# A change to a kernel

A Trainium2 kernel in raw Bass for eight cores. Each change is traced through the code before it is run; then its result is given, and at the end why.

## The inputs

From the reference program:

~~~python
D_MODEL = 1024
BATCH = 8
SEQ = 2048
DEPTH = 1
DEC_BATCH = 128
DEC_SEQ = 8
PAST_LEN = 16384
PAGE_SIZE = 128
RET_HEADS = 4
RET_DK = D_MODEL // RET_HEADS
RET_DV = D_MODEL // RET_HEADS
RET_WIDTH = RET_HEADS * RET_DV
RET_CHUNK = 128
ROPE_BASE = 10000.0
CONV_DIM = D_MODEL
CONV_WIDTH = 3
MEM_LEN = 256
MEM_HEADS = 4
MEM_HEAD_DIM = D_MODEL // MEM_HEADS
MEM_WIDTH = MEM_HEADS * MEM_HEAD_DIM
N_BRANCH = 3
EPS = 1e-6
IN_SIZES = (RET_HEADS * RET_DK, RET_HEADS * RET_DK, RET_WIDTH, RET_WIDTH,
            CONV_DIM, CONV_DIM, CONV_DIM, CONV_DIM,
            MEM_WIDTH, MEM_WIDTH, N_BRANCH * D_MODEL)
IN_TOTAL = sum(IN_SIZES)
kernel_name = 'hybrid_retention_shortconv_memxattn_step'
def setup_inputs(seed: int = 0) -> dict:
    key = jax.random.key(seed)
    ks = jax.random.split(key, 24)
    f32 = jnp.float32
    nrm = lambda k, s, sc: jax.random.normal(k, s, f32) * sc
    return {
        'x_prompt': nrm(ks[0], (BATCH, SEQ, D_MODEL), 1.0),
        'x_sample': nrm(ks[1], (DEC_BATCH, DEC_SEQ, D_MODEL), 1.0),
        'state_ret': nrm(ks[2], (DEPTH, DEC_BATCH, RET_HEADS, RET_DK, RET_DV), 0.5),
        'state_conv': nrm(ks[3], (DEPTH, DEC_BATCH, CONV_WIDTH - 1, CONV_DIM), 1.0),
        'cache_mem_k': nrm(ks[4], (DEPTH, DEC_BATCH, MEM_LEN, MEM_HEADS, MEM_HEAD_DIM), 1.0),
        'cache_mem_v': nrm(ks[5], (DEPTH, DEC_BATCH, MEM_LEN, MEM_HEADS, MEM_HEAD_DIM), 1.0),
        'mem_prompt': nrm(ks[6], (BATCH, MEM_LEN, D_MODEL), 1.0),
        'norm_g': 1.0 + nrm(ks[7], (DEPTH, D_MODEL), 0.02),
        'w_in': nrm(ks[8], (DEPTH, D_MODEL, IN_TOTAL), D_MODEL ** -0.5),
        'b_gate': nrm(ks[9], (DEPTH, N_BRANCH * D_MODEL), 0.02),
        'ret_norm_g': 1.0 + nrm(ks[10], (DEPTH, RET_HEADS, RET_DV), 0.02),
        'conv_w': nrm(ks[11], (DEPTH, CONV_WIDTH, CONV_DIM), CONV_WIDTH ** -0.5),
        'conv_b': nrm(ks[12], (DEPTH, CONV_DIM), 0.02),
        'w_ret_o': nrm(ks[13], (DEPTH, RET_WIDTH, D_MODEL), RET_WIDTH ** -0.5),
        'w_conv_o': nrm(ks[14], (DEPTH, CONV_DIM, D_MODEL), CONV_DIM ** -0.5),
        'w_mem_o': nrm(ks[15], (DEPTH, MEM_WIDTH, D_MODEL), MEM_WIDTH ** -0.5),
        'w_out': nrm(ks[16], (DEPTH, D_MODEL, D_MODEL), D_MODEL ** -0.5),
        'mem_norm_g': 1.0 + nrm(ks[17], (DEPTH, D_MODEL), 0.02),
        'w_mem_kv': nrm(ks[18], (DEPTH, D_MODEL, 2 * MEM_WIDTH), D_MODEL ** -0.5),
        'final_norm_g': 1.0 + nrm(ks[19], (D_MODEL,), 0.02),
    }
~~~

## The kernel

This version passes the check below. Parts that the changes do not touch are left out, as marked.

~~~python
import contextlib
import numpy as np
import concourse.bass as bass
import concourse.mybir as mybir
from concourse.bass_utils import run_bass_kernel_spmd
F32 = mybir.dt.float32
BF16 = mybir.dt.bfloat16
AF = mybir.ActivationFunctionType
ALU = mybir.AluOpType
AX = mybir.AxisListType
NCORES = 8
D = 1024
LP = 2048
NB = 16
LS = 8
NS = NB * LS
NT = LP + NS
NTILE = NT // 128
PAST = 16384
EPS = 1e-6
RC2 = 256
GROUPS = [(0, 512), (512, 512), (1024, 512), (1536, 512), (2048, 128)]
COMPUTE = ('pe', 'act', 'dve', 'pool')
ENGS = ('pe', 'act', 'dve', 'pool', 'sp')
class Buf:
    __slots__ = ('name', 'last_w', 'reads', 'excl')
    def __init__(self, name='', excl=False):
        self.name = name
        self.last_w = None
        self.reads = []
        self.excl = excl
class Op:
    __slots__ = ('eng', 'idx', 'fn', 'waits', 'signal', 'sem', 'val', 'is_dma', 'signo', 'tag')
    def __init__(self, eng, idx, fn, is_dma):
        self.eng = eng
        self.idx = idx
        self.fn = fn
        self.waits = []
        self.signal = False
        self.sem = None
        self.val = 0
        self.is_dma = is_dma
        self.signo = 0
def _flat(x):
    out = []
    for i in x:
        if isinstance(i, (list, tuple)):
            out.extend(_flat(i))
        else:
            out.append(i)
    return out
class Plan:
    def __init__(self):
        self.streams = {e: [] for e in ENGS}
        self.waited = {e: {} for e in ENGS}
        self.waited_dma = {e: {} for e in ENGS}
        self.dma_counts = {}
        self.out_sems = set()
        self.disabled = False
        self.tag = 'init'
    def _dep(self, ev, d, kind):
# ... lines 62 to 78 left out
        ev.waits.append(d)
    def op(self, eng, fn, reads=(), writes=(), dma_sem=None, is_out=False):
        reads = _flat(reads)
        writes = _flat(writes)
        st = self.streams[eng]
        ev = Op(eng, len(st), fn, dma_sem is not None)
        ev.tag = self.tag
        if self.disabled:
            return ev
        best = {}
        def cand(d, kind):
            key = ('d', d.sem) if d.is_dma else ('e', d.eng, kind == 'war')
            cur = best.get(key)
            if cur is None or (d.val > cur[0].val if d.is_dma else d.idx > cur[0].idx):
                best[key] = (d, kind)
        for b in reads:
            if b.last_w is not None:
                cand(b.last_w, 'raw')
            if b.excl:
                for r in b.reads:
                    cand(r, 'war')
        for b in writes:
            if b.last_w is not None:
                cand(b.last_w, 'waw')
            for r in b.reads:
                cand(r, 'war')
        for (d, kind) in best.values():
            self._dep(ev, d, kind)
        for b in reads:
            if not ev.is_dma:
                b.reads = [r for r in b.reads if r.is_dma or r.eng != ev.eng]
            b.reads.append(ev)
        for b in writes:
            b.last_w = ev
            b.reads = []
        if dma_sem is not None:
            v = self.dma_counts.get(dma_sem, 0) + 16
            self.dma_counts[dma_sem] = v
            ev.sem = dma_sem
            ev.val = v
            if is_out:
                self.out_sems.add(dma_sem)
        st.append(ev)
        return ev
    def emit(self, nc):
# ... lines 124 to 130 left out
        with contextlib.ExitStack() as es:
            esem = {e: es.enter_context(nc.semaphore('c_' + e)) for e in COMPUTE}
            dsem = {k: es.enter_context(nc.semaphore('d_%s' % (k,))) for k in self.dma_counts}
# ... lines 134 to 153 left out
def _consts():
    half = 128
    inv = (np.float32(10000.0) ** (-(np.arange(half, dtype=np.float32)) / np.float32(half))).astype(np.float32)
    pos = np.concatenate([np.arange(LP, dtype=np.float32),
                          np.tile(PAST + np.arange(LS, dtype=np.float32), NB)]).astype(np.float32)
# ... lines 159 to 162 left out
    def dec(C):
        idx = np.arange(C, dtype=np.float32)
        diff = idx[:, None] - idx[None, :]
        inner = np.where(diff[None] >= 0, np.exp(lg[:, None, None] * np.maximum(diff, 0.0)[None]), 0.0)
        inner = inner.astype(np.float32)
        qd = np.exp(lg[None, :] * (idx[:, None] + 1.0)).astype(np.float32)
        kd = np.exp(lg[None, :] * (C - 1.0 - idx[:, None])).astype(np.float32)
        cd = np.exp(lg * C).astype(np.float32)
        return inner, qd, kd, cd
# ... lines 172 to 216 left out
def _pack_weights(ws):
    blocks = _wblocks()
    wb = np.empty((len(blocks), 128, 8, 512), dtype=np.float32)
    for i, blk in enumerate(blocks):
        for (name, c0, n, off) in blk:
            part = ws[name][:, c0:c0 + n].reshape(8, 128, n).transpose(1, 0, 2)
            if i < 8:
                wb[i].reshape(128, 4, 8, 128)[:, off // 128] = part
            else:
                wb[i, :, :, off:off + n] = part
    return wb.reshape(len(blocks), 128, 4096)
def build_nc(stop=99, dbg=0):
    consts, CDX, CDS = _consts()
    nc = bass.Bass("TRN2", target_bir_lowering=False)
    def din(name, shape):
        return nc.dram_tensor(name, list(shape), F32, kind="ExternalInput").ap()
    def dout(name, shape):
        return nc.dram_tensor(name, list(shape), F32, kind="ExternalOutput").ap()
# ... lines 235 to 249 left out
    P = Plan()
    with contextlib.ExitStack() as es:
        def sb(name, shape, dt=F32):
            return es.enter_context(nc.sbuf_tensor(name, list(shape), dt))
        def psb(name, shape, dt=F32):
            return es.enter_context(nc.psum_tensor(name, list(shape), dt))
# ... lines 256 to 258 left out
        B_hTt = [[Buf('hTa'), Buf('hTb')] for _ in range(NTILE)]
# ... lines 260 to 263 left out
        NSLOT = 4
# ... lines 265 to 267 left out
        qms = sb("qms", [128, 1024], BF16); pms = sb("pms", [128, 1024], BF16)
        B_mx = Buf('maskX'); B_qx = Buf('qdecX')
# ... lines 270 to 279 left out
        psf = [psb("psf%d" % i, [128, 512], F32) for i in range(6)]
        psh = [psb("psh%d" % i, [128, 1024], BF16) for i in range(2)]
        B_psf = [Buf('psf%d' % i, True) for i in range(6)]
        B_psh = [Buf('psh%d' % i, True) for i in range(2)]
        free_f = list(range(6))
        free_h = list(range(2))
        def falloc():
            return free_f.pop(0)
        def ffree(i):
            free_f.append(i)
        def halloc():
            return free_h.pop(0)
        def hfree(i):
            free_h.append(i)
        class Arena:
            def __init__(self, t, n, rs):
                self.t = t
                self.rs = rs
                self.bufs = [Buf('ar') for _ in range((n + rs - 1) // rs)]
            def view(self, off, size, parts=128):
                return self.t[0:parts, off:off + size], self.bufs[off // self.rs:(off + size - 1) // self.rs + 1]
        AF_N = 4096
        AH_N = 8192
# ... lines 303 to 309 left out
        ssb = sb("ssb", [128, 64])
        stat_i = [0]
        def stat():
            i = stat_i[0] % 8
            stat_i[0] += 1
            return i
# ... lines 316 to 319 left out
        NTF = 4
# ... lines 321 to 327 left out
        def tfa():
            i = tf_i[0] % tf_n[0]
            tf_i[0] += 1
            return i
        NTH = 4
# ... lines 333 to 335 left out
        def tha():
            i = th_i[0] % NTH
            th_i[0] += 1
            return i
        def sl(g):
            return slice(GROUPS[g][0], GROUPS[g][0] + GROUPS[g][1])
        def ld(dst, src, sem, extra=()):
            P.op('sp', lambda e: e.dma_start(out=dst, in_=src), writes=[B_c] + list(extra), dma_sem=sem)
        P.op('pool', lambda e: e.memset(ones[:], 1.0), writes=[B_c])
        P.op('pool', lambda e: e.memset(mhalf[:], -0.5), writes=[B_c])
        P.op('pool', lambda e: e.memset(epsb[:], EPS), writes=[B_c])
        P.op('pool', lambda e: e.memset(epsb4[:], 4.0 * EPS), writes=[B_c])
        B_id = Buf('ident')
        RC = [B_c]
        blocks = _wblocks()
        wstate = {'issued': 0, 'next': 0}
        def wissue(upto, after=()):
            while wstate['issued'] < min(upto, len(blocks)):
                i = wstate['issued']
                s = i % NSLOT
                assert i > 0
                P.op('pool', lambda e, i=i, s=s: e.dma_start(out=wsl[s][:].rearrange("p k n -> p (k n)"), in_=wb[i]),
                     reads=list(after), writes=[B_w[s]], dma_sem='w%d' % s)
                wstate['issued'] += 1
        def wquarter(q, after=()):
            P.op('pool', lambda e: e.dma_start(out=wsl[0][:].rearrange("p k n -> p (k n)")[:, q * 1024:(q + 1) * 1024],
                                               in_=wb[0][:, q * 1024:(q + 1) * 1024]),
                 reads=list(after), writes=[B_w[0][q]], dma_sem='w0q%d' % q)
        def wget():
            i = wstate['next']
            wstate['next'] += 1
            assert i < wstate['done'] + NSLOT
            wissue(i + 1)
            s = i % NSLOT
            return wsl[s], B_w[s]
        def wdone():
            wstate['done'] += 1
            wissue(wstate['done'] + NSLOT)
        wstate['done'] = 0
        def mm(out, lhsT, rhs, start, stop, reads, wbuf):
            P.op('pe', lambda e: e.matmul(out, lhsT=lhsT, rhs=rhs, start=start, stop=stop), reads=reads, writes=[wbuf])
        def tr(out, in_, ident, reads, wbuf):
            P.op('pe', lambda e: e.transpose(out=out, in_=in_, identity=ident), reads=reads + [B_id], writes=[wbuf])
        def rstd_of(sumsq_ap, out_ap, n, bufs, pre=1.0):
            s = 1.0 / (pre * pre)
            P.op('act', lambda e: e.activation(out=out_ap, in_=sumsq_ap, func=AF.Sqrt, bias=epsb[:, 0:1], scale=s / n),
                 reads=bufs + RC, writes=bufs)
            P.op('dve', lambda e: e.reciprocal(out=out_ap, in_=out_ap), reads=bufs, writes=bufs)
        def norm_tile(src_ap, g_tile, gbuf, xi, nparts=128):
            st = stat()
            sa = ssb[:, st * 4:st * 4 + 1]
            sb_ = ssb[:, st * 4 + 1:st * 4 + 2]
            P.op('act', lambda e: e.activation(out=hb[xi][:], in_=xbuf[xi][:], func=AF.Square, accum_out=sa),
                 reads=[B_x[xi]], writes=[B_hb[xi], B_st[st]])
            rstd_of(sa, sb_, D, [B_st[st]])
            P.op('dve', lambda e: e.scalar_tensor_tensor(out=hb[xi][:], in0=xbuf[xi][:], scalar=sb_, in1=g_tile[:],
                                                         op0=ALU.mult, op1=ALU.mult),
                 reads=[B_x[xi], B_st[st], gbuf], writes=[B_hb[xi]])
        def transpose8(xi, dst3, dbufs, dbufs2=None):
            hi = halloc()
            for k in range(8):
                tr(psh[hi][:, k * 128:(k + 1) * 128], hb[xi][:, k * 128:(k + 1) * 128], idb[:], [B_hb[xi]], B_psh[hi])
            src3 = psh[hi][:].rearrange("p (k t) -> p k t", k=8)
            P.op('act', lambda e: e.copy(out=dst3[:, 0:4, :], in_=src3[:, 0:4, :]), reads=[B_psh[hi]], writes=dbufs)
            P.op('dve', lambda e: e.tensor_copy(out=dst3[:, 4:8, :], in_=src3[:, 4:8, :]), reads=[B_psh[hi]],
                 writes=dbufs if dbufs2 is None else dbufs2)
            hfree(hi)
        if stop < 2:
            P.disabled = True
        def xtile_src(t):
            return xp[t * 128:(t + 1) * 128, :] if t < 16 else xs
        P.tag = 'p2'
        NXR = 6
        for i in range(4):
            _v, _b = arF.view(i * 1024, 1024); xbuf.append(_v); B_x.append(_b)
            _v, _b = arH.view(i * 1024, 1024); hb.append(_v); B_hb.append(_b)
        mflat = mgd[:].rearrange("p k t -> p (k t)")
        xr = [mflat[:, i * 2048:(i + 1) * 2048].bitcast(F32) for i in range(6)]
        hr = [mflat[:, 12288 + i * 1024:12288 + (i + 1) * 1024] for i in range(5)]
        B_xr = [Buf('xr') for _ in xr]; B_hr = [Buf('hr') for _ in hr]
        B_scr0 = B_xr + B_hr
        x0 = {'ld': 0, 'n': 0, 'm': 0, 't': 0}
        def x_load(after=()):
            t = x0['ld']
            if t < NTILE:
                x0['ld'] += 1
                P.op('sp', lambda e: e.dma_start(out=xr[t % 6], in_=xtile_src(t)), reads=list(after), writes=[B_xr[t % 6]], dma_sem='x%d' % (t % 6))
        def x_sq():
            t = x0['n']
            x0['n'] += 1
            c = 32 + t
            sa = ssb[:, c:c + 1]
            P.op('act', lambda e: e.activation(out=hr[t % 5], in_=xr[t % 6], func=AF.Square, scale=1.0 / 32, accum_out=sa),
                 reads=[B_xr[t % 6]], writes=[B_hr[t % 5], B_xs[t]])
            P.op('pool', lambda e: e.tensor_scalar(out=sa, in0=sa, scalar1=EPS, scalar2=None, op0=ALU.add), reads=[B_xs[t]], writes=[B_xs[t]])
            P.op('pool', lambda e: e.tensor_tensor(out=sa, in0=sa, in1=mhalf[:, 0:1], op=ALU.pow), reads=[B_xs[t]] + RC, writes=[B_xs[t]])
        def x_mul():
            t = x0['m']
            x0['m'] += 1
            sa = ssb[:, 32 + t:33 + t]
            P.op('dve', lambda e: e.scalar_tensor_tensor(out=hr[t % 5], in0=xr[t % 6], scalar=sa, in1=gaux[:], op0=ALU.mult, op1=ALU.mult),
                 reads=[B_xr[t % 6], B_xs[t], B_gaux], writes=[B_hr[t % 5]])
            if t == 1:
                for _ in range(4):
                    x_load(after=[B_xs[2]])
            elif t > 1:
                x_load()
        def x_tr():
            t = x0['t']
            x0['t'] += 1
            hi = halloc()
            for k in range(8):
                tr(psh[hi][:, k * 128:(k + 1) * 128], hr[t % 5][:, k * 128:(k + 1) * 128], idb[:], [B_hr[t % 5]], B_psh[hi])
            src3 = psh[hi][:].rearrange("p (k t) -> p k t", k=8)
            dst3 = hT[:, :, t * 128:(t + 1) * 128]
            P.op('dve', lambda e: e.tensor_copy(out=dst3[:, 0:5, :], in_=src3[:, 0:5, :]), reads=[B_psh[hi]], writes=[B_hTt[t][0]])
            P.op('act', lambda e: e.copy(out=dst3[:, 5:8, :], in_=src3[:, 5:8, :]), reads=[B_psh[hi]], writes=[B_hTt[t][1]])
            hfree(hi)
        B_xs = [Buf('xs') for _ in range(NTILE)]
        B_k = Buf('svec'); B_k2 = Buf('qdecS')
        P.op('act', lambda e: e.activation(out=ssb[:, 60:61], in_=epsb[:, 0:1], func=AF.Square), reads=[B_c], writes=[Buf('dummy')])
        x_load()
        idv = tf[5][:, 0:128]
        P.op('sp', lambda e: e.dma_start(out=idv, in_=c_ident), writes=[B_tf[5]], dma_sem='c1')
        x_load()
        P.op('sp', lambda e: e.dma_start(out=gaux[:], in_=norm_g.partition_broadcast(128)), writes=[B_gaux], dma_sem='gaux')
        x_load()
        x_load()
        P.op('sp', lambda e: e.dma_start(out=svec[:], in_=svec_in), writes=[B_k], dma_sem='c2')
        P.op('dve', lambda e: e.tensor_copy(out=idb[:], in_=idv), reads=[B_tf[5]], writes=[B_id])
        W4 = [w[:].rearrange("p k n -> p (k n)").rearrange("p (q k c) -> p q k c", q=4, k=8) for w in wsl]
        def tile_mm(f, q, t):
            c0 = (t % 4) * 128
            for k in range(8):
                mm(psf[f][:, c0:c0 + 128], W4[0][:, q, k, :], hT[:, k, t * 128:(t + 1) * 128], k == 0, k == 7, [B_hTt[t], B_w[0][q]], B_psf[f])
        wquarter(0, after=[B_xr[0]])
        x_sq()
        wquarter(2)
        x_sq()
        wquarter(1)
        x_mul()
        x_sq()
        wquarter(3)
        x_mul()
        x_sq()
        fu0 = falloc()
        x_tr()
        tile_mm(fu0, 0, 0)
        x_mul()
        x_tr()
        tile_mm(fu0, 0, 1)
        x_mul()
        x_tr()
        tile_mm(fu0, 0, 2)
        x_tr()
        tile_mm(fu0, 0, 3)
        P.op('dve', lambda e: e.tensor_scalar(out=hbg[:], in0=bg, scalar1=0.5, scalar2=None, op0=ALU.mult),
             reads=[B_k], writes=[B_k])
        RC = RC + [B_k]
        RCq = RC + [B_k2]
        def project_items(bidx, first, hook=None):
            for j in range(4):
                W, BW = wget()
                for c2 in range(2):
                    fc = j * 2 + c2
                    for g in range(5):
                        P.tag = 'proj%d' % bidx
                        n = GROUPS[g][1]
                        fg = falloc()
                        for k in range(8):
                            mm(psf[fg][:, 0:n], W[:, k, 256 + c2 * 128:256 + (c2 + 1) * 128], hT[:, k, sl(g)], k == 0, k == 7,
                               [B_hT, BW], B_psf[fg])
                        fy = falloc()
                        for k in range(8):
                            mm(psf[fy][:, 0:n], W[:, k, c2 * 128:(c2 + 1) * 128], ob[:, k, sl(g)], k == 0, k == 7,
                               [B_ob[k][g], BW], B_psf[fy])
                        ti = tfa()
                        bcol = bidx * 8 + fc
                        P.op('act', lambda e, fg=fg, ti=ti, n=n, bcol=bcol: e.activation(
                            out=tf[ti][:, 0:n], in_=psf[fg][:, 0:n], func=AF.Tanh, bias=hbg[:, bcol:bcol + 1], scale=0.5),
                            reads=[B_psf[fg]] + RC, writes=[B_tf[ti]])
                        ffree(fg)
                        if first:
                            P.op('dve', lambda e, fy=fy, ti=ti, n=n, fc=fc, g=g: e.scalar_tensor_tensor(
                                out=mgd[:, fc, sl(g)], in0=tf[ti][:, 0:n], scalar=1.0, in1=psf[fy][:, 0:n],
                                op0=ALU.add, op1=ALU.mult),
                                reads=[B_tf[ti], B_psf[fy]], writes=[B_mg[fc][g]] + B_scr0)
                        else:
                            t2 = tfa()
                            P.op('dve', lambda e, fy=fy, ti=ti, t2=t2, n=n: e.scalar_tensor_tensor(
                                out=tf[t2][:, 0:n], in0=tf[ti][:, 0:n], scalar=1.0, in1=psf[fy][:, 0:n],
                                op0=ALU.add, op1=ALU.mult),
                                reads=[B_tf[ti], B_psf[fy]], writes=[B_tf[t2]])
                            P.op('pool', lambda e, t2=t2, n=n, fc=fc, g=g: e.tensor_tensor(
                                out=mgd[:, fc, sl(g)], in0=tf[t2][:, 0:n], in1=mgd[:, fc, sl(g)], op=ALU.add),
                                reads=[B_tf[t2], B_mg[fc][g]], writes=[B_mg[fc][g]])
                        ffree(fy)
                        if c2 == 1 and g == 4:
                            wdone()
                            if hook is not None:
                                hook(j)
                        yield fc, g
        def pull(it, n):
            for _ in range(n):
                if next(it, None) is None:
                    return
        def project_branch(bidx, first, hook=None):
            pull(project_items(bidx, first, hook), 99)
        if stop < 3:
            P.disabled = True
        tf_n[0] = NTF + 6
        scT, BL_scT = arF.view(0, 256)
# ... lines 548 to 559 left out
        def mem_norm(t):
# ... lines 561 to 571 left out
            P.op('dve', lambda e: e.tensor_scalar(out=sa, in0=sa, scalar1=1.0 / D, scalar2=EPS, op0=ALU.mult, op1=ALU.add),
                 reads=[B_st[st]], writes=[B_st[st]])
            P.op('pool', lambda e: e.tensor_tensor(out=sa, in0=sa, in1=mhalf[:, 0:1], op=ALU.pow), reads=[B_st[st]] + RC, writes=[B_st[st]])
            P.op('dve', lambda e: e.scalar_tensor_tensor(out=memb[t], in0=memx[t], scalar=sa, in1=gaux[:], op0=ALU.mult, op1=ALU.mult),
                 reads=B_memx[t] + [B_st[st], B_gaux], writes=B_memb[t])
        def mem_norm_t(t):
            hi = halloc()
            for k in range(8):
                tr(psh[hi][:, k * 128:(k + 1) * 128], memb[t][:, k * 128:(k + 1) * 128], idb[:], B_memb[t], B_psh[hi])
            src3 = psh[hi][:].rearrange("p (k t) -> p k t", k=8)
            P.op('dve', lambda e: e.tensor_copy(out=memT[:, :, t * 128:(t + 1) * 128], in_=src3), reads=[B_psh[hi]], writes=BL_memT)
            hfree(hi)
        def conv_item(c, g, W, BW, pi, po, slot=None, banks=()):
            if True:
                P.tag = 'conv'
                n = GROUPS[g][1]
                def grp(si, q):
                    if q in banks:
                        if slot:
                            slot(si, 1)
                        return banks[q]
                    f = falloc()
                    if slot:
                        slot(si, 0)
                    for k in range(8):
                        mm(psf[f][:, 0:n], W[:, q, k, :], hT[:, k, sl(g)], k == 0, k == 7, [B_hTg[g], BW[q]], B_psf[f])
                    if slot:
                        slot(si, 1)
                    return f
                fcu = grp(0, 0)
                fcc = grp(1, 2)
                t_cu = tfa()
                P.op('act', lambda e, fcu=fcu, t_cu=t_cu, n=n: e.copy(out=tf[t_cu][:, 0:n], in_=psf[fcu][:, 0:n]),
                     reads=[B_psf[fcu]], writes=[B_tf[t_cu]])
                ffree(fcu)
                if g < 4:
                    pb, Bp = pre[pi], B_pre[pi]
                    if g == 0:
                        P.op('pool', lambda e, pb=pb: e.memset(pb[:, 0:2], 0.0), writes=Bp)
                    else:
                        P.op('dve', lambda e, pb=pb, po=po: e.tensor_copy(out=pb[:, 0:2], in_=pre[po][:, 512:514]),
                             reads=B_pre[po], writes=Bp)
                    cur = pb[:, 2:514]; m1 = pb[:, 1:513]; m2 = pb[:, 0:512]
                    def v3(a):
                        return a
                else:
                    pb, Bp = preS, BL_preS
                    P.op('pool', lambda e, c=c: e.tensor_copy(out=preS[:, :, 0:2],
                                                              in_=scT[:, c, :].rearrange("p (b r) -> p b r", r=2)),
                         reads=BL_scT, writes=Bp)
                    cur = pb[:, :, 2:10]; m1 = pb[:, :, 1:9]; m2 = pb[:, :, 0:8]
                    def v3(a):
                        return a.rearrange("p (b t) -> p b t", t=8)
                P.op('dve', lambda e, fcc=fcc, t_cu=t_cu, n=n, cur=cur, v3=v3: e.tensor_tensor(
                    out=cur, in0=v3(psf[fcc][:, 0:n]), in1=v3(tf[t_cu][:, 0:n]), op=ALU.mult),
                    reads=[B_psf[fcc], B_tf[t_cu]], writes=Bp)
                ffree(fcc)
                t_cv = tfa()
                P.op('act', lambda e, t_cv=t_cv, cur=cur, n=n, c=c, v3=v3: e.activation(
                    out=v3(tf[t_cv][:, 0:n]), in_=cur, func=AF.Identity, bias=cbias[:, c:c + 1], scale=cw[:, 2, c:c + 1]),
                    reads=Bp + RC, writes=[B_tf[t_cv]])
                fcb = grp(2, 1)
                P.op('dve', lambda e, t_cv=t_cv, m1=m1, n=n, c=c, v3=v3: e.scalar_tensor_tensor(
                    out=v3(tf[t_cv][:, 0:n]), in0=m1, scalar=cw[:, 1, c:c + 1], in1=v3(tf[t_cv][:, 0:n]),
                    op0=ALU.mult, op1=ALU.add), reads=Bp + [B_tf[t_cv]] + RC, writes=[B_tf[t_cv]])
                P.op('dve', lambda e, t_cv=t_cv, m2=m2, n=n, c=c, v3=v3: e.scalar_tensor_tensor(
                    out=v3(tf[t_cv][:, 0:n]), in0=m2, scalar=cw[:, 0, c:c + 1], in1=v3(tf[t_cv][:, 0:n]),
                    op0=ALU.mult, op1=ALU.add), reads=Bp + [B_tf[t_cv]] + RC, writes=[B_tf[t_cv]])
                fcg = grp(3, 3)
                t_th = tfa()
                P.op('act', lambda e, fcg=fcg, t_th=t_th, n=n: e.activation(
                    out=tf[t_th][:, 0:n], in_=psf[fcg][:, 0:n], func=AF.Silu),
                    reads=[B_psf[fcg]], writes=[B_tf[t_th]])
                ffree(fcg)
                P.op('dve', lambda e, fcb=fcb, t_cv=t_cv, n=n: e.tensor_tensor(
                    out=tf[t_cv][:, 0:n], in0=psf[fcb][:, 0:n], in1=tf[t_cv][:, 0:n], op=ALU.mult),
                    reads=[B_psf[fcb], B_tf[t_cv]], writes=[B_tf[t_cv]])
                ffree(fcb)
                P.op('pool', lambda e, t_cv=t_cv, t_th=t_th, n=n, c=c, g=g: e.tensor_tensor(
                    out=ob[:, c, sl(g)], in0=tf[t_cv][:, 0:n], in1=tf[t_th][:, 0:n], op=ALU.mult),
                    reads=[B_tf[t_cv], B_tf[t_th]], writes=[B_ob[c][g]])
                if g == 3:
                    P.op('pool', lambda e, c=c, pb=pb: e.tensor_copy(out=nct[:, c * 2:c * 2 + 2], in_=pb[:, 512:514]), reads=Bp, writes=BL_nct)
                if g == 4:
                    P.op('pool', lambda e, c=c: e.tensor_copy(out=nct[:, 16 + c * 32:16 + (c + 1) * 32].rearrange("p (b r) -> p b r", r=2),
                                                              in_=preS[:, :, 8:10]), reads=Bp, writes=BL_nct)
        wstate['issued'] = 1
        wstate['next'] = 2
        W0, BW0 = W4[0], B_w[0]
        W1, BW1 = W4[1], B_w[1]
        def slot_a(si, post):
            if post and si == 1:
                x_sq()
            elif post and si == 2:
                x_mul()
                x_sq()
                wissue(2)
        conv_item(0, 0, W0, BW0, 0, 0, slot=slot_a, banks={0: fu0})
        P.tag = 'conv'
        fb = {q: falloc() for q in (0, 2, 1, 3)}
        x_tr()
        for t in range(4, 8):
            if t < 7:
                x_mul()
                if t < 6:
                    x_sq()
                x_tr()
            for q in (0, 2, 1, 3):
                tile_mm(fb[q], q, t)
        def x_slot(si, post):
            if si % 2 == 1:
                return
            if not post:
                if x0['t'] < min(NTILE, x0['lim']) and x0['t'] < x0['m']:
                    x_tr()
            else:
                if x0['m'] < x0['n']:
                    x_mul()
                if x0['n'] < NTILE:
                    x_sq()
        x0['lim'] = 0
        conv_item(0, 1, W0, BW0, 0, 0, slot=x_slot, banks=fb)
        for (c, g, lim) in ((1, 0, 10), (1, 1, 12), (0, 2, 14), (1, 2, 16), (0, 3, 17), (1, 3, 17), (0, 4, 17), (1, 4, 17)):
            x0['lim'] = lim
            conv_item(c, g, (W0, W1)[c], (BW0, BW1)[c], c, c, slot=x_slot)
            if (c, g) == (1, 1):
                wissue(3)
            if (c, g) == (1, 2):
                wissue(4)
                P.op('sp', lambda e: e.dma_start(out=qdecS[:].rearrange("p h i -> p (h i)"), in_=c_qdecS.rearrange("h i -> (h i)").partition_broadcast(128)),
                     writes=[B_k2], dma_sem='c3')
        assert x0['t'] == NTILE
        wdone()
        wdone()
        for c in range(2, 8):
            W, BW = wget()
            W = W4[c % NSLOT]
            if 3 <= c < 6:
                mem_norm(c - 3)
            for g in range(5):
                conv_item(c, g, W, BW, g % 2, 1 - g % 2)
                if 4 <= c < 6 and g == 1:
                    mem_norm_t(c - 4)
            wdone()
        P.op('sp', lambda e: e.dma_start(out=ncp, in_=nct[:, 0:16]), reads=BL_nct, dma_sem='o_nc', is_out=True)
        P.op('sp', lambda e: e.dma_start(out=ncs, in_=nct[:, 16:272]), reads=BL_nct, dma_sem='o_nc', is_out=True)
        if stop < 4:
            P.disabled = True
        _v, BL_KT = arF.view(0, 1024); KT = _v.bitcast(BF16).rearrange("p (k m) -> p k m", k=8)
        _v, BL_Vp = arF.view(1024, 1024); Vp = _v.bitcast(BF16).rearrange("p (t d) -> p t d", t=2)
        _v, BL_gs = arF.view(2048, 256); gs = _v
        _v, BL_Ps = arF.view(2304, 128); Ps = _v.bitcast(BF16)
        _v, BL_os = arF.view(2560, 128); osb = _v.bitcast(BF16)
        P.op('pool', lambda e: e.memset(qms[:], 0.0), writes=[B_mx])
        P.op('pool', lambda e: e.memset(pms[:], 0.0), writes=[B_qx])
        kvr = []; kvf = []; B_kvr = []
        for i in range(4):
# ... lines 729 to 733 left out
        NKV = len(kvf)
        kv_next = [0]
        def kv_fill(upto):
            while kv_next[0] < min(upto, 32):
                G = kv_next[0]
                kv_next[0] += 1
                hh, L = G // 8, G % 8
                src = (cmk if L < 4 else cmv)[hh, L % 4]
                ri = G % NKV
                P.op('pool', lambda e, ri=ri, src=src: e.dma_start(out=kvf[ri], in_=src), writes=B_kvr[ri], dma_sem='kv%d' % ri)
        def mem_kv(j):
            P.tag = 'p1'
            W, BW = wget()
            if j < 2:
                for cp in range(2):
                    fi = falloc()
                    for c2 in range(2):
                        c = cp * 2 + c2
                        for k in range(8):
                            mm(psf[fi][:, c2 * 256:c2 * 256 + 256], W[:, k, c * 128:(c + 1) * 128], memT[:, k, :],
                               k == 0, k == 7, BL_memT + [BW], B_psf[fi])
                    ch = j * 4 + cp * 2
                    P.op('dve', lambda e, fi=fi, ch=ch: e.tensor_copy(
                        out=KT[:, ch:ch + 2, :], in_=psf[fi][:].rearrange("p (c m) -> p c m", c=2)),
                        reads=[B_psf[fi]], writes=BL_KT)
                    P.op('act', lambda e, fi=fi, cp=cp: e.copy(out=stg[cp][:], in_=psf[fi][:]), reads=[B_psf[fi]], writes=[B_stg[cp]])
                    ffree(fi)
                    P.op('sp', lambda e, ch=ch, cp=cp: e.dma_start(
                        out=nmk[ch * 128:(ch + 2) * 128, :].rearrange("(c p) m -> p c m", p=128),
                        in_=stg[cp][:].rearrange("p (c m) -> p c m", c=2)), reads=[B_stg[cp]], dma_sem='o_stg%d' % cp, is_out=True)
            else:
                for t in range(2):
                    fi = falloc()
                    for k in range(8):
                        mm(psf[fi][:], memT[:, k, t * 128:(t + 1) * 128], W[:, k, :], k == 0, k == 7, BL_memT + [BW], B_psf[fi])
                    P.op('dve', lambda e, fi=fi, t=t: e.tensor_copy(out=Vp[:, t, (j - 2) * 512:(j - 1) * 512], in_=psf[fi][:]),
                         reads=[B_psf[fi]], writes=BL_Vp)
                    P.op('act', lambda e, fi=fi, t=t: e.copy(out=stg[t][:], in_=psf[fi][:]), reads=[B_psf[fi]], writes=[B_stg[t]])
                    ffree(fi)
                    dst = nmv[t * 128:(t + 1) * 128, (j - 2) * 512:(j - 1) * 512]
                    P.op('sp', lambda e, dst=dst, t=t: e.dma_start(out=dst, in_=stg[t][:]), reads=[B_stg[t]],
                         dma_sem='o_stg%d' % t, is_out=True)
            wdone()
            kv_fill((1, 2, 3, 4)[j])
        project_branch(1, True, hook=mem_kv)
        if stop < 5:
            P.disabled = True
        tf_n[0] = NTF + 4
        B_nm = [[Buf('nm') for _ in range(2)] for _ in range(2)]
# ... lines 783 to 787 left out
        def diag(t, half):
            a = t[:, half * 512:(half + 1) * 512]
            return bass.AP(tensor=a.tensor, offset=a.offset, ap=[a.ap[0], [128, 4], [40, 4], [1, 8]])
        def four(a):
            return a.rearrange("p (j r t) -> p j r t", j=4, r=4)
        wmem = {}
        def mem_w(h):
            if h not in wmem:
                wmem[h] = wget()
            return wmem[h]
        def proj_q(h, g):
            W, BW = mem_w(h)
            qi = tha()
            for dch in range(2):
                fi = falloc()
                for k in range(8):
                    mm(psf[fi][:], W[:, k, dch * 128:(dch + 1) * 128], hT[:, k, sl(g)], k == 0, k == 7, [B_hT, BW], B_psf[fi])
                P.op('act', lambda e, fi=fi, dch=dch: e.activation(out=th_[qi][:, dch * 512:dch * 512 + 512], in_=psf[fi][:], func=AF.Copy, scale=1.0 / 16),
                     reads=[B_psf[fi]], writes=[B_th[qi]])
                ffree(fi)
            return qi
        def proj_g(h, g, ech):
            W, BW = mem_w(h)
            ti = tfa()
            fi = falloc()
            for k in range(8):
                mm(psf[fi][:], W[:, k, 256 + ech * 128:256 + (ech + 1) * 128], hT[:, k, sl(g)], k == 0, k == 7, [B_hT, BW], B_psf[fi])
            P.op('act', lambda e: e.activation(out=tf[ti], in_=psf[fi][:], func=AF.Tanh, scale=0.5),
                 reads=[B_psf[fi]], writes=[B_tf[ti]])
            P.op('dve', lambda e: e.scalar_tensor_tensor(out=tf[ti], in0=tf[ti], scalar=1.0, in1=psf[fi][:], op0=ALU.add, op1=ALU.mult),
                 reads=[B_psf[fi], B_tf[ti]], writes=[B_tf[ti]])
            ffree(fi)
            return ti
        def samp_proj(h):
            P.tag = 'mem_s'
            W, BW = mem_w(h)
            fi = falloc()
            for dch in range(2):
                for k in range(8):
                    mm(psf[fi][:, dch * 128:dch * 128 + 128], W[:, k, dch * 128:(dch + 1) * 128], hT[:, k, LP:NT], k == 0, k == 7, [B_hT, BW], B_psf[fi])
            for dch in range(2):
                P.op('act', lambda e, dch=dch: e.activation(out=diag(qms, dch), in_=four(psf[fi][:, dch * 128:dch * 128 + 128]), func=AF.Copy, scale=1.0 / 16),
                     reads=[B_psf[fi]], writes=[B_mx])
            ffree(fi)
            f2 = falloc()
            for k in range(8):
                mm(psf[f2][:, 0:256], hT[:, k, LP:NT], W[:, k, 256:512], k == 0, k == 7, [B_hT, BW], B_psf[f2])
            P.op('act', lambda e: e.activation(out=gs, in_=psf[f2][:, 0:256], func=AF.Tanh, scale=0.5), reads=[B_psf[f2]], writes=BL_gs)
            P.op('dve', lambda e: e.scalar_tensor_tensor(out=gs, in0=gs, scalar=1.0, in1=psf[f2][:, 0:256], op0=ALU.add, op1=ALU.mult),
# ... lines 837 to 839 left out
        def samp_quad(h, L):
            P.tag = 'mem_s'
            s = L % 4
            G = h * 8 + L
# ... lines 844 to 853 left out
        def samp_soft(h):
            f = sacc[0]
            P.op('dve', lambda e: e.tensor_reduce(out=nm_s, in_=psf[f][:, 0:256], axis=AX.X, op=ALU.max, negate=True),
                 reads=[B_psf[f]], writes=[B_sst])
            P.op('act', lambda e: e.activation(out=Ps, in_=psf[f][:, 0:256], func=AF.Exp, bias=nm_s, scale=1.0, accum_out=rd_s),
                 reads=[B_psf[f], B_sst], writes=BL_Ps + [B_sst])
            ffree(f)
            P.op('dve', lambda e: e.reciprocal(out=rd_s, in_=rd_s), reads=[B_sst], writes=[B_sst])
            P.op('dve', lambda e: e.tensor_scalar(out=Ps, in0=Ps, scalar1=rd_s, scalar2=0.5, op0=ALU.mult, op1=ALU.mult),
                 reads=[BL_Ps, B_sst], writes=BL_Ps)
        def samp_pt(h):
            hi = halloc()
            for mch in range(2):
                tr(psh[hi][:, mch * 128:(mch + 1) * 128], Ps[:, mch * 128:(mch + 1) * 128], idb[:], BL_Ps, B_psh[hi])
            for mch in range(2):
                P.op('dve', lambda e, mch=mch: e.tensor_copy(out=diag(pms, mch), in_=four(psh[hi][:, mch * 128:(mch + 1) * 128])),
                     reads=[B_psh[hi]], writes=[B_qx])
            hfree(hi)
        def samp_out(h):
            f = sacc[0]
            P.op('dve', lambda e: e.tensor_tensor(out=osb, in0=psf[f][:, 0:256], in1=gs, op=ALU.mult),
                 reads=[B_psf[f]] + BL_gs, writes=BL_os)
            ffree(f)
        def samp_fin(h):
            hi = halloc()
            for ech in range(2):
                tr(psh[hi][:, ech * 128:(ech + 1) * 128], osb[:, ech * 128:(ech + 1) * 128], idb[:], BL_os, B_psh[hi])
            P.op('act', lambda e: e.copy(out=ob[:, h * 2:h * 2 + 2, LP:NT], in_=psh[hi][:, 0:256].rearrange("p (c t) -> p c t", c=2)),
                 reads=[B_psh[hi]], writes=[B_ob[h * 2][4], B_ob[h * 2 + 1][4]])
            hfree(hi)
# ... lines 884 to 911 left out
        def p_trans(pi):
            P.tag = 'mem'
            hi = halloc()
            pti = tha()
            for mch in range(2):
                for c in range(4):
                    tr(psh[hi][:, mch * 512 + c * 128:mch * 512 + (c + 1) * 128], th_[pi][:, c * 256 + mch * 128:c * 256 + (mch + 1) * 128],
                       idb[:], [B_th[pi]], B_psh[hi])
            P.op('dve', lambda e: e.tensor_copy(out=th_[pti][:], in_=psh[hi][:]), reads=[B_psh[hi]], writes=[B_th[pti]])
            hfree(hi)
            return pti
        def pv(i, pti, gi):
            h, g = i // 4, i % 4
            P.tag = 'mem'
            for ech in range(2):
                fo = falloc()
                for mch in range(2):
                    mm(psf[fo][:], Vp[:, mch, h * 256 + ech * 128:h * 256 + (ech + 1) * 128],
                       th_[pti][:, mch * 512:mch * 512 + 512], mch == 0, mch == 1, BL_Vp + [B_th[pti]], B_psf[fo])
                P.op('dve', lambda e, ech=ech, fo=fo: e.tensor_tensor(
                    out=ob[:, h * 2 + ech, sl(g)], in0=psf[fo][:], in1=tf[gi[ech]], op=ALU.mult),
                    reads=[B_psf[fo], B_tf[gi[ech]]], writes=[B_ob[h * 2 + ech][g]])
                ffree(fo)
        def samp_step(i):
            h, g = i // 4, i % 4
            samp_quad(h, 2 * g)
            samp_quad(h, 2 * g + 1)
            if g == 1:
                samp_soft(h)
            if g == 3:
                samp_out(h)
        kv_fill(NKV)
        P.tag = 'mem'
# ... lines 945 to 987 left out
        def s_load(upto):
            while pr_next[0] < min(upto, 32):
                n = pr_next[0]
                pr_next[0] += 1
                P.op('sp', lambda e, n=n: e.dma_start(out=pr[n % 4], in_=sret[n]), writes=B_pr[n % 4], dma_sem='ss%d' % (n % 4))
# ... lines 993 to 1028 left out
        def ret_w(h):
            if h not in wret:
                wret[h] = wget() + wget()
            return wret[h]
        def tables(h):
            P.op('sp', lambda e: e.dma_start(out=maskX, in_=c_maskX[h]), writes=[B_mq], dma_sem='hc')
            P.op('sp', lambda e: e.dma_start(out=qdecX, in_=c_qdecX[h].partition_broadcast(128)), writes=[B_mq], dma_sem='hc')
        def load_cs(i):
            g = i % 4
            P.op('sp', lambda e: e.dma_start(out=csb[i % 2][:, 0:512], in_=c_cos[:, sl(g)]), writes=B_csb[i % 2], dma_sem='cs%d' % (i % 2))
            P.op('sp', lambda e: e.dma_start(out=csb[i % 2][:, 512:1024], in_=c_sin[:, sl(g)]), writes=B_csb[i % 2], dma_sem='cs%d' % (i % 2))
        def proj_rot(h, off, rs, n, cs, Bcs, lo, hi_, Bdst):
            WA, BWA, WB, BWB = ret_w(h)
# ... lines 1042 to 1058 left out
        def prot(i, off):
            h, g = i // 4, i % 4
            d = tha()
            proj_rot(h, off, sl(g), 512, csb[i % 2], B_csb[i % 2], th_[d][:, 0:512], th_[d][:, 512:1024], B_th[d])
            return d
        foS = [None]
        def samp_a(h):
            P.tag = 'ret_s'
            WA, BWA, WB, BWB = ret_w(h)
# ... lines 1068 to 1099 left out
        def s_cast(h, s_):
            for pp in range(2):
                n = (h * 4 + s_) * 2 + pp
                P.op('act', lambda e, pp=pp, n=n: e.copy(out=Sqf[:, pp * 1024:(pp + 1) * 1024], in_=pr[n % 4]),
                     reads=B_pr[n % 4], writes=BL_Sqb[pp * 4:(pp + 1) * 4])
        def s_out(h, s_):
            P.tag = 'ret_s'
            if s_ == 0:
                foS[0] = falloc()
                mm(psf[foS[0]][:, 0:256], stmS, vtmS, True, True, [BL_stmS, BL_vtmS], B_psf[foS[0]])
            f = foS[0]
            for dch in range(2):
                for j in range(4):
                    P.op('pe', lambda e, dch=dch, j=j: e.matmul(
                        psf[f][32 * j:32 * j + 32, 0:256], lhsT=qms[:, dch * 512 + (4 * j + s_) * 32:dch * 512 + (4 * j + s_) * 32 + 32],
                        rhs=Sqb[:, j, dch, :], start=False, stop=True, skip_group_check=True),
                        reads=[B_mx, BL_Sqb], writes=[B_psf[f]])
# ... lines 1117 to 1132 left out
        def rms_rows(views, bufs, n, outs, Bo):
            st = stat(); st2 = stat()
            for c in range(n):
                P.op('act', lambda e, c=c: e.activation(out=outs[c], in_=views[c], func=AF.Square, accum_out=ssb[:, st * 4 + c:st * 4 + c + 1]),
                     reads=[bufs[c]], writes=[Bo, B_st[st]])
            P.op('dve', lambda e: e.tensor_scalar(out=ssb[:, st2 * 4:st2 * 4 + n], in0=ssb[:, st * 4:st * 4 + n], scalar1=1.0 / 256, scalar2=EPS,
                                                  op0=ALU.mult, op1=ALU.add), reads=[B_st[st]], writes=[B_st[st2]])
            P.op('pool', lambda e: e.tensor_tensor(out=ssb[:, st2 * 4:st2 * 4 + n], in0=ssb[:, st2 * 4:st2 * 4 + n], in1=mhalf[:, 0:n], op=ALU.pow),
                 reads=[B_st[st2]] + RC, writes=[B_st[st2]])
            return ssb[:, st2 * 4:st2 * 4 + n], B_st[st2]
        def samp_c(h):
            P.tag = 'ret_s'
            f = foS[0]
            rs_, Brs = rms_rows([psf[f][:, 0:256]], [B_psf[f]], 1, [onS], BL_onS)
            def fin():
                P.op('dve', lambda e: e.scalar_tensor_tensor(out=onS, in0=psf[f][:, 0:256], scalar=rs_, in1=gsS, op0=ALU.mult, op1=ALU.mult),
                     reads=[B_psf[f], Brs, BL_gsS], writes=BL_onS)
                ffree(f)
            return fin
        def samp_d(h):
            P.tag = 'ret_s'
            hi = halloc()
            for ech in range(2):
                tr(psh[hi][:, ech * 128:(ech + 1) * 128], onS[:, ech * 128:(ech + 1) * 128], idb[:], BL_onS, B_psh[hi])
            for ech in range(2):
                P.op('act', lambda e, ech=ech: e.activation(out=ob[:, h * 2 + ech, LP:NT], in_=psh[hi][:, ech * 128:(ech + 1) * 128], func=AF.Copy,
                                                            scale=gretT[:, h * 2 + ech:h * 2 + ech + 1]),
                     reads=[B_psh[hi]] + RC, writes=[B_ob[h * 2 + ech][4]])
            hfree(hi)
        def tail(i):
            h, g = i // 4, i % 4
            hi = halloc()
            for ech in range(2):
                for c in range(4):
                    tr(psh[hi][:, ech * 512 + c * 128:ech * 512 + (c + 1) * 128], onb1[:, c, ech * 128:(ech + 1) * 128],
                       idb[:], B_onb1, B_psh[hi])
            for ech in range(2):
                P.op('act', lambda e, ech=ech: e.activation(out=ob[:, h * 2 + ech, sl(g)], in_=psh[hi][:, ech * 512:(ech + 1) * 512], func=AF.Copy,
                                                            scale=gretT[:, h * 2 + ech:h * 2 + ech + 1]),
                     reads=[B_psh[hi]] + RC, writes=[B_ob[h * 2 + ech][g]])
            hfree(hi)
        def qdec(qi, qdi):
            for dch in range(2):
                P.op('pool', lambda e, dch=dch: e.tensor_tensor(
                    out=th_[qdi][:, dch * 512:(dch + 1) * 512].rearrange("p (c i) -> p c i", c=2),
                    in0=th_[qi][:, dch * 512:(dch + 1) * 512].rearrange("p (c i) -> p c i", c=2),
                    in1=qdecX.unsqueeze(1).to_broadcast([128, 2, RC2]), op=ALU.mult),
                    reads=[B_th[qi], B_mq], writes=[B_th[qdi]])
        def vg_tile(WB, BWB, g, c):
            f = falloc()
            for k in range(8):
                mm(psf[f][:], hT[:, k, g * 512 + c * 128:g * 512 + (c + 1) * 128], WB[:, k, :], k == 0, k == 7, [B_hT, BWB], B_psf[f])
            P.op('act', lambda e: e.copy(out=vtm1[:, c, :], in_=psf[f][:, 0:256]), reads=[B_psf[f]], writes=B_vtm1)
            P.op('act', lambda e: e.activation(out=gsg1[:, c, :], in_=psf[f][:, 256:512], func=AF.Silu), reads=[B_psf[f]], writes=B_gsg1)
            ffree(f)
        def k_trans(ki, h):
            hi = halloc()
            for c in range(4):
                for dch in range(2):
                    tr(psh[hi][:, c * 256 + dch * 128:c * 256 + (dch + 1) * 128],
                       th_[ki][:, dch * 512 + c * 128:dch * 512 + (c + 1) * 128], idb[:], [B_th[ki]], B_psh[hi])
            for c in range(4):
                P.op('act', lambda e, c=c: e.activation(
                    out=kdt1[:, c, :], in_=psh[hi][:, c * 256:(c + 1) * 256], func=AF.Copy, scale=kdecX[:, h * 2 + c % 2:h * 2 + c % 2 + 1]),
                    reads=[B_psh[hi]] + BL_kdecX, writes=BL_kdt)
            hfree(hi)
# ... lines 1199 to 1227 left out
        def kv_cast(h, n):
            if n < 7:
                P.op('act', lambda e: e.copy(out=Sbf[(n + 1) % 2].rearrange("p c e -> p (c e)"), in_=S32),
                     reads=[BL_S32], writes=[B_Sbf[(n + 1) % 2]])
            else:
                P.op('sp', lambda e: e.dma_start(out=nrp[h].rearrange("(c p) e -> p c e", p=128), in_=S32.rearrange("p (c e) -> p c e", c=2)),
                     reads=[BL_S32], dma_sem='o_nrp', is_out=True)
# ... lines 1235 to 1252 left out
        def o_norm(fo):
            ov = [psf[fo[c // 2]][:, (c % 2) * 256:(c % 2) * 256 + 256] for c in range(4)]
            rs_, Brs = rms_rows(ov, [B_psf[fo[c // 2]] for c in range(4)], 4, [onb1[:, c, :] for c in range(4)], B_onb1)
            def fin():
                for c in range(4):
                    P.op('dve', lambda e, c=c: e.scalar_tensor_tensor(
                        out=onb1[:, c, :], in0=ov[c], scalar=rs_[:, c:c + 1], in1=gsg1[:, c, :],
                        op0=ALU.mult, op1=ALU.mult), reads=[B_psf[fo[c // 2]], Brs, B_gsg1], writes=B_onb1)
                ffree(fo[0]); ffree(fo[1])
            return fin
        load_cs(0)
        tables(0)
        P.tag = 'ret'
# ... lines 1266 to 1271 left out
        for i in range(16):
            h, g = i // 4, i % 4
            WA, BWA, WB, BWB = ret_w(h)
# ... lines 1275 to 1331 left out
        P.tag = 'ret'
# ... lines 1333 to 1335 left out
        NFX = 10
# ... lines 1337 to 1342 left out
        def xload(t):
            if t < NTILE:
                P.op('sp', lambda e: e.dma_start(out=fx[t % NFX], in_=xtile_src(t)), writes=B_fx[t % NFX], dma_sem='f%d' % (t % NFX))
        P.tag = 'final'
# ... lines 1347 to 1355 left out
        P.tag = 'final'
# ... lines 1357 to 1374 left out
            def fin():
                P.op('dve', lambda e: e.reciprocal(out=sa, in_=sa), reads=[B_st[st]], writes=[B_st[st]])
                P.op('dve', lambda e: e.scalar_tensor_tensor(
                    out=v, in0=v, scalar=sa, in1=gaux[:], op0=ALU.mult, op1=ALU.mult),
                    reads=[B, B_st[st], B_gaux], writes=[B])
                dst = yp[t * 128:(t + 1) * 128, :] if t < 16 else ys
                P.op('sp', lambda e: e.dma_start(out=dst, in_=v), reads=[B],
                     dma_sem='o_f%d' % (t % NFX), is_out=True)
# ... lines 1383 to 1393 left out
_CACHE = {}
def kernel(x_prompt, x_sample, state_ret, state_conv, cache_mem_k, cache_mem_v, mem_prompt,
# ... lines 1396 to 1428 left out
    R = res.results
# ... lines 1430 to 1441 left out
~~~

## The check

Each version is built for the chip and then run in the instruction-level simulator with its race detector on. The run must end, and the outputs must be finite and agree with the reference within bounds. A version can fail by a data race, a semaphore race, a deadlock, NaN or inf, wrong values, a read of memory that it has not written, or a refusal by the build. The simulator fills memory that was never written with NaN and refuses most reads of bytes that still belong to an earlier tile. The race detector takes semaphore waits and drains, with what follows from them, as order. Queue order serves between TensorE's matmuls and transposes, except in the row-tile case below; on another engine it does not order a compute instruction's write after an earlier compute instruction's read, whatever the distance. It also counts as data races, when nothing orders them, two engines on one PSUM bank and 32-partition quadrant, reads included; two matmuls from different row tiles of one tiling mode into one bank and quadrant; and two Pool instructions in which different Q7 cores both read or both write the same 16 partitions, the cores being counted from each operand's start partition. A wait on an engine's compute instruction covers its earlier compute instructions. Most reads of SBUF or PSUM bytes last written under another tensor's name are refused, padding included.

## Change 1, to the kernel above

~~~diff
--- before.py
+++ after.py
@@ -440,7 +440,7 @@
                     x_load(after=[B_xs[2]])
             elif t > 1:
                 x_load()
-        def x_tr():
+        def x_tr(later=False):
             t = x0['t']
             x0['t'] += 1
             hi = halloc()
@@ -448,9 +448,16 @@
                 tr(psh[hi][:, k * 128:(k + 1) * 128], hr[t % 5][:, k * 128:(k + 1) * 128], idb[:], [B_hr[t % 5]], B_psh[hi])
             src3 = psh[hi][:].rearrange("p (k t) -> p k t", k=8)
             dst3 = hT[:, :, t * 128:(t + 1) * 128]
-            P.op('dve', lambda e: e.tensor_copy(out=dst3[:, 0:5, :], in_=src3[:, 0:5, :]), reads=[B_psh[hi]], writes=[B_hTt[t][0]])
-            P.op('act', lambda e: e.copy(out=dst3[:, 5:8, :], in_=src3[:, 5:8, :]), reads=[B_psh[hi]], writes=[B_hTt[t][1]])
+            def evict():
+                if t < 4:
+                    P.op('dve', lambda e: e.tensor_copy(out=dst3, in_=src3), reads=[B_psh[hi]], writes=B_hTt[t])
+                else:
+                    P.op('dve', lambda e: e.tensor_copy(out=dst3[:, 0:5, :], in_=src3[:, 0:5, :]), reads=[B_psh[hi]], writes=[B_hTt[t][0]])
+                    P.op('act', lambda e: e.copy(out=dst3[:, 5:8, :], in_=src3[:, 5:8, :]), reads=[B_psh[hi]], writes=[B_hTt[t][1]])
             hfree(hi)
+            if later:
+                return evict
+            evict()
         B_xs = [Buf('xs') for _ in range(NTILE)]
         B_k = Buf('svec'); B_k2 = Buf('qdecS')
         P.op('act', lambda e: e.activation(out=ssb[:, 60:61], in_=epsb[:, 0:1], func=AF.Square), reads=[B_c], writes=[Buf('dummy')])
@@ -468,6 +475,12 @@
             c0 = (t % 4) * 128
             for k in range(8):
                 mm(psf[f][:, c0:c0 + 128], W4[0][:, q, k, :], hT[:, k, t * 128:(t + 1) * 128], k == 0, k == 7, [B_hTt[t], B_w[0][q]], B_psf[f])
+        P.op('pool', lambda e: e.memset(qms[:], 0.0), writes=[B_mx])
+        fwarm = falloc()
+        def warm(n):
+            for _ in range(n):
+                mm(psf[fwarm][:], qms[:, 0:128], qms[:, 128:640], True, True, [B_mx], B_psf[fwarm])
+        warm(28)
         wquarter(0, after=[B_xr[0]])
         x_sq()
         wquarter(2)
@@ -480,15 +493,20 @@
         x_sq()
         fu0 = falloc()
         x_tr()
+        warm(3)
+        x_sq()
+        x_mul()
+        x_tr()
         tile_mm(fu0, 0, 0)
+        warm(2)
         x_mul()
         x_tr()
         tile_mm(fu0, 0, 1)
-        x_mul()
+        warm(2)
         x_tr()
         tile_mm(fu0, 0, 2)
-        x_tr()
         tile_mm(fu0, 0, 3)
+        ffree(fwarm)
         P.op('dve', lambda e: e.tensor_scalar(out=hbg[:], in0=bg, scalar1=0.5, scalar2=None, op0=ALU.mult),
              reads=[B_k], writes=[B_k])
         RC = RC + [B_k]
@@ -660,21 +678,23 @@
         W0, BW0 = W4[0], B_w[0]
         W1, BW1 = W4[1], B_w[1]
         def slot_a(si, post):
-            if post and si == 1:
+            if post and si == 0:
+                x_mul()
+            elif post and si == 1:
                 x_sq()
             elif post and si == 2:
                 x_mul()
                 x_sq()
                 wissue(2)
+            elif not post and si == 3:
+                x_tr()
         conv_item(0, 0, W0, BW0, 0, 0, slot=slot_a, banks={0: fu0})
         P.tag = 'conv'
         fb = {q: falloc() for q in (0, 2, 1, 3)}
         x_tr()
         for t in range(4, 8):
-            if t < 7:
+            if t < 6:
                 x_mul()
-                if t < 6:
-                    x_sq()
                 x_tr()
             for q in (0, 2, 1, 3):
                 tile_mm(fb[q], q, t)
~~~

### Trace

1. Hunks in order.
   - `x_tr(later=False)` gains an inner `evict`. For t < 4 a single DVE copy of all eight k writes both halves of `B_hTt[t]`. For t >= 4 the 5/3 split between DVE and ACT stays.
   - An early Pool memset of `qms` (`B_mx`), a PSUM bank `fwarm = falloc()`, `warm(n)` and `warm(28)` are added.
   - The start sequence gains `warm(3)`, `x_sq()`, an `x_mul()` moved earlier, and an `x_tr()` before the first `tile_mm`. A later `x_mul()` and `x_tr()` are dropped, and `ffree(fwarm)` is added.
   - `slot_a` gains `x_mul()` at (0, post) and `x_tr()` at (3, pre).
   - The t = 4..7 loop changes to `if t < 6:` and loses its `x_sq()`.

2. `x_tr`. `hfree(hi)` now runs before `evict()`. Could another `halloc` take the bank first? `later` is never passed as true, so `evict()` follows at once, before any other planning, and a later user of `B_psh[hi]` is ordered by that Buf. `t`, `hi`, `src3` and `dst3` are locals of each call, so the closures keep the right values. For t < 4 the DVE copy reads bf16 PSUM and writes SBUF, legal by the Trainium skill's PSUM page, and `writes=B_hTt[t]` names both Bufs that `tile_mm` reads. This closes.

3. Warm-up. `qms` is bf16 [128, 1024], and the memset with `writes=[B_mx]` fills it all. `warm` reads columns 0:128 as lhsT and 128:640 as rhs with `[B_mx]`, so the PE waits on the Pool memset. The output is 512 fp32 columns, exactly one bank. `fwarm` takes bank 0 and `fu0` bank 1. Start and stop are both True, and no engine reads bank 0 before its next owner issues its own start. The later `memset(qms[:], 0.0)` also writes `B_mx`, so it waits for the PE reads. In bank 1, `tile_mm` runs its four column groups one after another, each beginning and ending before the next. Nothing else has that bank open. No fault here.

4. Bank pool. After `ffree(fwarm)` the list is 2, 3, 4, 5, 0. In `conv_item(0, 0)` the quarters 2, 1, 3 need up to three banks, with `fu0` passed in through `banks`. All are freed by the end, so `fb` finds four of six. No exhaustion.

5. Counters up to `fu0`, with n for `x_sq`, m for `x_mul` and t for `x_tr`. The unchanged calls are x_sq 0, x_sq 1, x_mul 0, x_sq 2, x_mul 1, x_sq 3. So n = 4, m = 2. `x_mul` at t = 1 issues loads 4, 5, 6, 7 into `xr` slots 4, 5, 0, 1. Then come x_tr 0, the new x_sq 4 (`xr[4]`, `hr[4]`), x_mul 2, x_tr 1, tile_mm 0, x_mul 3, x_tr 2, tile_mm 1, x_tr 3, tile_mm 2, tile_mm 3. State: n = 5, m = 4, t = 4. Each x_tr has its x_mul before it, and each `tile_mm` its x_tr.

6. `slot_a` in `conv_item(0, 0, ..., banks={0: fu0})`. For q = 0 the branch `if q in banks` calls only `slot(0, 1)`: x_mul 4, valid since x_sq 4 ran. `slot(1, 1)`: x_sq 5 into `hr[0]`, whose x_tr 0 is already planned. `slot(2, 1)`: x_mul 5, then x_sq 6 into `hr[1]`, then `wissue(2)`. `slot(3, 0)`: x_tr 4. State: n = 7, m = 6, t = 5. After the item, the bare `x_tr()` does tile 5, so t = 6.

7. The loop `for t in range(4, 8)`. Trip t = 4: x_mul 6 reads the statistic of x_sq 6, then x_tr 6; m = 7, t = 7. Trip t = 5: `if t < 6` holds, so `x_mul()` takes index 7 while n is still 7. Has x_sq 7 run? The old code had four x_sq, two in `slot_a` and two in the loop, eight in all. The new code has five, two and none: seven, indices 0 to 6. The statistic of tile 7 does not exist yet.

8. What x_mul 7 reads: `sa = ssb[:, 32 + t:33 + t]` is column 39, as the fp32 scalar of `scalar_tensor_tensor`. Is there another writer? In printed code so far, `ssb` is written at column 60 by the dummy activation and at 32 to 38 by x_sq. `stat()` gives columns 0 to 31 only. The lines after the declaration of `ssb` are partly left out and show no write to it. The only printed writer of column 39 is x_sq 7. `B_xs[7].last_w` is None, so `P.op` adds no wait for it, and DVE reads bytes that nothing wrote.

9. When does x_sq 7 come? `x_slot` runs in the next item, `conv_item(0, 1, ...)`. On its first post call, `x0['m'] < x0['n']` is 8 < 7, false, and then `x_sq()` runs for tile 7. That is after x_mul 7, and `B_xs[7]` carries the earlier read as a WAR, so the plan orders the write behind the read. It is therefore no race: the read is before the write on every schedule.

10. Downstream. x_tr 7 transposes `hr[2]`, the product of tile 7 and the unwritten scalar, into `hT` columns 896:1024. These are read by `tile_mm(fb[q], q, 7)` and by everything that projects group 1. The memory fill there is NaN. The late x_sq 7 also reads `xr[1]`, which by then has been refilled by load 13, issued in x_mul 7. That is ordered through `B_xr[1]` and affects only an unused statistic.

11. The rest of the pipeline. From x_slot on, each post call does one x_mul (when m < n) and one x_sq. With n = 8 after the first call, x_mul 8 comes at the third post call. Group 2 needs tiles 8 to 11 before item (0, 2). Pre calls give x_tr 8 in (1, 0), 9 and 10 in (1, 1), and 11 at the first pre call of (0, 2), before its matmuls. No deadlock, and `assert x0['t'] == NTILE` is reachable, so the build is not what stops it.

12. Weighing. Warm-up, banks, eviction and memory space hold. The certain fault is x_mul 7 reading `ssb[:, 39:40]` before x_sq 7 fills it, on every schedule and ahead of any output. It should be met first as a read of memory never written. If that read is let through, it shows as NaN. The forecast is a failure by an unwritten read.

Verdict before the run: it reads memory that it has not written, or goes out of bounds (chance of passing: 3 in 100).

### Result

The version read memory that it had not written, or went out of bounds.

~~~text
RuntimeError: Attempt to read data for sbuf tensor ssb (id: 29) accessed memory that's uninitialized
~~~

## Trying a fix

Step 8 found this fault: the message's `ssb` (id: 29) is the tensor whose column 39 `x_mul` reads for tile 7. The second loop trip needs an eighth `x_sq()` before it. Placing it in trip 4 keeps the early transposes.

~~~diff
--- before.py
+++ after.py
@@ -696,4 +696,6 @@
             if t < 6:
                 x_mul()
+                if t < 5:
+                    x_sq()
                 x_tr()
             for q in (0, 2, 1, 3):
~~~

`x_sq` 7 now precedes `x_mul` 7. It reads load 7 in `xr[1]` before load 13 replaces it, and writes `hr[2]` after `x_tr` 2. The loop ends at n = m = t = 8, the same state as in the kernel before the change, so `x_slot` continues as before. The warm-up matmuls were never shown passing on a full run and remain the main risk, but their Bufs and bank appear sound. Chance of passing: 93 in 100.

The patched version passed the check.

The run confirms that the eighth `x_sq()` closes the unwritten read; the patched version was not run on a chip. The patch cures the fault, adds no order beyond the missing statistic's own, and keeps the warm-up matmuls, whole-tile evictions and early transposes. The call could also have stood in `slot_a`, in its branch for `not post and si == 3`. The pass tests the hunks together, so none is proven alone.

## Why change 1 failed

The rule is that for most reads the bytes must be written before an instruction reads them, those of a scalar operand included. It comes from the check's refusal of unwritten memory; the missing write comes from the code. `B_xs[7]` could not help, because `P.op` waits only for a writer already planned. What protected these lines before the change was the count: four calls of `x_sq()` before `conv_item(0, 0, ...)`, two in `slot_a` and two in the group loop kept `x0['n']` above `x0['m']` at every `x_mul`. A chip (not run) would scale tile 7 by whatever the unwritten column held, so its outputs there could not be relied on.

The trace in hindsight. The forecast was right. Step 7 decided it by counting the calls of `x_sq`; step 8 named the column and step 9 the late writer, and the recount agrees with all three.

One false step, 10: the late `x_sq` 7 "affects only an unused statistic". It also writes `hr[2]` through `out=hr[t % 5]`, after `x_tr` 7 has read it, so this is harmless here. Step 11 is loose as well: `x_slot` returns at once for odd `si`, so its "each post call" and "third post call" hold only when the calls at `si` 0 and 2 are counted; its tile order stands.

Step 9's ordering of the late write rests on `_dep`, which is partly left out. The result settles that the read of `ssb` is refused before any NaN is reported. The patched version's pass shows, in the simulator, that the warm-up matmuls, bank order and whole-tile DVE eviction hold there.

To carry over. When a change shifts calls of counter-driven producer and consumer helpers between sites, as with `x_sq`, `x_mul` and `x_tr`, recount all counters call by call and check that each consumer's index is below its producer's count.
